# A change to a kernel

A Trainium2 kernel in Tile. Each change is traced through the code before it is run; then its result is given, and at the end why.

## The inputs

From the reference program:

~~~python
D_MODEL = 1024
BATCH = 1
SEQ = 2048
DEPTH = 1
DEC_BATCH = 1
DEC_SEQ = 4096
PAST_LEN = 128
HEAD_DIM = 64
MIX_W = D_MODEL
A_HEADS = 4
A_W = A_HEADS * HEAD_DIM
LORA = 64
B_HEADS = 4
B_W = B_HEADS * HEAD_DIM
DILATED_PAIRS = ((128, 1), (512, 4), (2048, 16))
C_HEADS = 8
C_KV_HEADS = 2
C_QW = C_HEADS * HEAD_DIM
C_KVW = C_KV_HEADS * HEAD_DIM
C_RADIUS = 128
ROPE_THETA = 10000.0
RMS_EPS = 1e-5
HEADNORM_EPS = 64e-5
NEG_INF = -1e30
SHIFT_SPLITS = (A_W, A_W, A_W, LORA, LORA, LORA, LORA)
TSHIFT_W = sum(SHIFT_SPLITS)
REST_SPLITS = (A_W, B_W, B_W, B_W, B_W, C_QW, C_KVW, C_KVW, C_QW)
IN_W = TSHIFT_W + sum(REST_SPLITS)
kernel_name = "hybrid_bidir_rwkv7_dilated_swa_encoder"
_drawn_inputs = setup_inputs
def setup_inputs(seed: int = 0) -> dict:
    key = jax.random.key(seed)
    ks = jax.random.split(key, 20)
    nrm = jax.random.normal
    f32 = jnp.float32
    return {
        "x_prompt": nrm(ks[0], (BATCH, SEQ, D_MODEL), f32),
        "x_sample": nrm(ks[1], (DEC_BATCH, DEC_SEQ, D_MODEL), f32),
        "norm_g": 1.0 + 0.1 * nrm(ks[2], (DEPTH, D_MODEL), f32),
        "w_in": nrm(ks[3], (DEPTH, D_MODEL, IN_W), f32) * D_MODEL ** -0.5,
        "tshift_mu": jax.random.uniform(ks[4], (DEPTH, TSHIFT_W), f32),
        "rwkv_w0": -2.0 + nrm(ks[5], (DEPTH, 2, A_W), f32),
        "rwkv_w2": 0.1 * nrm(ks[6], (DEPTH, 2, LORA, A_W), f32),
        "rwkv_a0": 0.5 * nrm(ks[7], (DEPTH, 2, A_W), f32),
        "rwkv_a2": 0.1 * nrm(ks[8], (DEPTH, 2, LORA, A_W), f32),
        "rwkv_k_k": 0.85 + 0.05 * nrm(ks[9], (DEPTH, A_W), f32),
        "rwkv_k_a": 1.0 + 0.05 * nrm(ks[10], (DEPTH, A_W), f32),
        "rwkv_r_k": 0.1 * nrm(ks[11], (DEPTH, A_HEADS, HEAD_DIM), f32),
        "ln_x_w": 1.0 + 0.1 * nrm(ks[12], (DEPTH, A_W), f32),
        "ln_x_b": 0.01 * nrm(ks[13], (DEPTH, A_W), f32),
        "attn_sink": 0.5 * nrm(ks[14], (DEPTH, C_HEADS), f32),
        "w_out": nrm(ks[15], (DEPTH, MIX_W, D_MODEL), f32) * MIX_W ** -0.5,
        "final_g": 1.0 + 0.1 * nrm(ks[16], (D_MODEL,), f32),
    }
def setup_inputs(seed=0):
    import zlib
    import numpy as np
    out = dict(_drawn_inputs(seed))
    spreads = {}
    factors = {'rwkv_w2': 2.828,
     'rwkv_k_k': 200.0,
     'rwkv_k_a': 2.923,
     'ln_x_b': 8.0,
     'attn_sink': 104.382}
    for name, (base, spread) in spreads.items():
        noise = np.random.default_rng([zlib.crc32(name.encode()), seed]).standard_normal(out[name].shape)
        drawn = base * np.exp(spread * noise) if base else spread * noise
        out[name] = __import__('jax').numpy.asarray(drawn.astype(out[name].dtype))
    for name, factor in factors.items():
        out[name] = (out[name] * factor).astype(out[name].dtype)
    return out
~~~

## The kernel

This version passes the check below. Parts that the changes do not touch are left out, as marked.

~~~python
import math
import concourse.bass as bass
import concourse.tile as tile
from concourse import mybir
from concourse.masks import make_identity
F32 = mybir.dt.float32
F32R = mybir.dt.float32r
F16 = mybir.dt.float16
I32 = mybir.dt.int32
AF = mybir.ActivationFunctionType
ALU = mybir.AluOpType
AX = mybir.AxisListType
PSUM = bass.MemoryType.PSUM
DRAM = bass.MemoryType.DRAM
D = 1024
NK = 8
BLK = 512
# ... lines 18 to 20 left out
def rotating(*engines):
    state = [0]
# ... lines 23 to 27 left out
def load_split(env, pool, psp, stage, src, ncol, fs, dest, gvec, extra=0, ptag="ps", done=None, quick=False):
    nc = env.nc
    ng = (ncol + 511) // 512
    for g in range(ng):
        c0, c1 = g * 512, min(ncol, g * 512 + 512)
        n = c1 - c0
        hi, lo = dest(g, n)
        w = stage()
        for half in range(2):
# ... lines 37 to 44 left out
        nc.vector.tensor_reduce(m1, mx, axis=AX.X, op=ALU.max, apply_absolute_value=True)
# ... lines 46 to 75 left out
def norm_xhat(env, sq, b, pool, psp, out, quick=False):
    nc = env.nc
    nm = f"{sq.n}{b}"
    tok = slice(b * BLK, (b + 1) * BLK)
    rs = pool.tile([128, BLK], F32, tag="rs", name=f"rs{nm}", bufs=1)
    xs = []
    acc = rs
    for k in range(NK):
        xs.append(env.xpool.tile([128, BLK], F32, tag="xt", name=f"xt{nm}{k}", bufs=8))
        env.dma().dma_start(xs[k], sq.xT[128 * k:128 * k + 128, tok]) if quick else \
            nc.sync.dma_start(xs[k], sq.xT[128 * k:128 * k + 128, tok])
        s = acc if k == 0 else pool.tile([128, BLK], F32, tag="tmp", name=f"sq{nm}{k}", bufs=6)
# ... lines 88 to 91 left out
    ps = psp.tile([128, BLK], F32, tag="ps", name=f"pss{nm}")
# ... lines 93 to 99 left out
    ps = psp.tile([128, BLK], F32, tag="ps", name=f"psr{nm}")
# ... lines 101 to 113 left out
def split_xhat(env, pool, xt, rs, k, nm, nx, out, place=None, later=False):
# ... lines 115 to 126 left out
def load_xhat(env, sq, b, pool, nx, n, xpool=None, place=None):
    nc = env.nc
    nm = f"{sq.n}{b}"
# ... lines 130 to 154 left out
    g0 = pool.tile([128, n], F32, tag="tmp", name="g0" + nm, bufs=env.ntmp)
    nc.scalar.activation(g0, ps, AF.Copy, scale=half)
    th = pool.tile([128, n], F32, tag="tmp", name="gth" + nm, bufs=env.ntmp)
    nc.scalar.activation(th, g0, AF.Tanh)
    nc.vector.scalar_tensor_tensor(out, th, 1.0, g0, op0=ALU.add, op1=ALU.mult)
def rope(env, pool, t1, t2, cos, sin, nm, out=None):
    nc = env.nc
    P, n = t1.shape
    m = [pool.tile([128, n], F32, tag="tmp", name=f"rp{i}{nm}", bufs=env.ntmp) for i in range(4)]
# ... lines 164 to 172 left out
def lora_weights(env, W, pool, psp):
# ... lines 174 to 177 left out
        w = pool.tile([128, 2, 256], F32, tag="tmp", name="lora" + n, bufs=env.ntmp)
# ... lines 179 to 183 left out
    pt = psp.tile([128, BLK], F32, tag="ps", name="lora_pt")
# ... lines 185 to 199 left out
    pb = psp.tile([128, BLK], F32, tag="ps", name="lora_pb")
# ... lines 201 to 206 left out
    env.ls, env.li = q[:, 1:3], q[:, 3:5]
    env.l2 = []
    sa = pool.tile([128, 1], F32, tag="lsa", name="lora_sa", bufs=1)
    nc.vector.tensor_copy(sa, pb[:, 1:2])
    for i, w in enumerate(ws):
        hi, lo = (pool.tile([128, 2, 256], F16, tag="tmp", name=f"l2{i}{x}", bufs=env.ntmp) for x in "hl")
        sc = sa if i else q[:, 0:1]
        nc.scalar.activation(hi, w, AF.Copy, scale=sc)
        nc.vector.scalar_tensor_tensor(lo, w, sc, hi, op0=ALU.mult, op1=ALU.subtract)
        env.l2.append([env.dp.tile([128, 2, 256], F16, name=f"l2d{i}{x}") for x in "hl"])
# ... lines 217 to 219 left out
def weight_factors(env, name, ncol):
    W = Env()
# ... lines 222 to 229 left out
def split_ahead(env, W, pool, psp):
    nc = env.nc
    def dest(g, n):
        hi = env.wbuf[:, 16384:20480].rearrange("p (k e) -> p k e", k=NK)
        return [t[:, :, :n] for t in (hi, pool.tile([128, NK, 512], F16, tag="wd", name=f"wd{g}{W.name}", bufs=1))]
    def done(g, hi, lo):
        n = hi.shape[2]
        W.dram.append([env.dp.tile([128, NK, n], F16, name=f"wdr{i}{g}{W.name}") for i in range(2)])
# ... lines 238 to 245 left out
    for g, dr in enumerate(W.dram):
        for t, d in zip((W.h, W.l), dr):
            env.nc.sync.dma_start(t[:, :, 512 * g:512 * g + d.shape[2]], d)
def stage1(env, seqs):
    nc, tc = env.nc, env.tc
    with tc.tile_pool(name="s1st", bufs=2, reuse_waits="tile") as st, \
            tc.tile_pool(name="s1x", bufs=8, reuse_waits="tile") as env.xpool, \
            tc.tile_pool(name="s1w", bufs=1, reuse_waits="tile") as wp, \
            tc.tile_pool(name="s1a", bufs=4, space=PSUM, reuse_waits="tile") as acc, \
            tc.tile_pool(name="s1b", bufs=4, space=PSUM, reuse_waits="tile") as psp:
        W = weight_factors(env, "w_a", COLS_A)
        W.h = wp.tile([128, NK, COLS_A], F16, name="wh_a")
        W.l = wp.tile([128, NK, COLS_A], F16, name="wl_a")
        env.WB, env.WC = weight_factors(env, "w_b", COLS_B), weight_factors(env, "w_c", COLS_C)
        with tc.tile_pool(name="s1", bufs=2, reuse_waits="tile") as pool, tc.tile_pool(name="s1o", bufs=1, reuse_waits="tile") as op:
# ... lines 261 to 275 left out
            N = len(blocks)
# ... lines 277 to 332 left out
def shift_a(env, sq, b, raw, pool, op, psp):
    nc = env.nc
    nm = f"{sq.n}{b}"
# ... lines 336 to 338 left out
    lh = op.tile([128, 2, BLK // RB, 2, RB], F16, tag="vtok", name="lh" + nm)
    lh = lh[:, 0], lh[:, 1]
    rw = op.tile([128, 16, 64], F32, tag="rw", name=f"rw{nm}")
    for e in (2, 3, 4, 5, 0, 1, 6, 7):
        t = pool.tile([128, BLK], F32, tag="tmp", name=f"sht{nm}{e}", bufs=6)
        nc.gpsimd.tensor_tensor(t, raw[:, e, 0:BLK], raw[:, e, 2:BLK + 2], ALU.add)
        u = pool.tile([128, BLK], F32, tag="tmp", name=f"shu{nm}{e}", bufs=6)
        nc.scalar.activation(u, raw[:, e, 1:BLK + 1], AF.Copy, scale=env.mu1[:, e:e + 1])
        d = v[:, e - 4] if e in (4, 5) else op.tile([128, BLK], F32, tag="sho", name=f"sho{nm}{e}", bufs=2)
        nc.vector.scalar_tensor_tensor(d, t, env.mu2[:, e:e + 1], u, op0=ALU.mult, op1=ALU.add)
        if e == 6:
            nc.scalar.activation(d, d, AF.Tanh)
        if e >= 6:
            nc.scalar.activation(lh[0][:, :, e - 6, :], r4(d), AF.Copy, scale=env.ls[:, e - 6:e - 5])
            nc.vector.scalar_tensor_tensor(lh[1][:, :, e - 6, :], r4(d), env.ls[:, e - 6:e - 5], lh[0][:, :, e - 6, :],
                                           op0=ALU.mult, op1=ALU.subtract)
        elif e not in (4, 5):
            nc.sync.dma_start(sq.RKX[b][:, e], d)
        if e in (2, 3):
            i = e - 2
            kr = op.tile([128, BLK], F32, tag=f"kr{i}", name=f"kr{nm}{i}")
            nc.vector.tensor_scalar(kr, d, env.kk[:, i:i + 1], None, op0=ALU.mult)
            krs.append(kr)
            s = rw.rearrange("p h o -> p (h o)")[:, BLK * i:BLK * i + BLK]
            nc.scalar.activation(s, kr, AF.Square)
            sqs.append(s)
    for dr in range(2):
# ... lines 366 to 368 left out
    pss = psp.tile([128, BLK], F32, tag="ps", name=f"kss{nm}")
# ... lines 370 to 378 left out
    nc.scalar.activation(rw, rn[:, 1].rearrange("p (h o) -> p h o", o=1).to_broadcast([128, 16, 64]), AF.Copy)
    vt = op.tile([128, 4, 256], F32, tag="vtok", name="vt" + nm)
    for t in range(4):
        ps = psp.tile([128, BLK], F32, tag="ps", name=f"vp{nm}{t}")
        for i in range(2):
            nc.tensor.transpose(ps[:, 128 * i:128 * i + 128], v[:, i, 128 * t:128 * t + 128], env.ident)
# ... lines 385 to 387 left out
    for i in range(2):
        ps = psp.tile([128, BLK], F32, tag="ps", name=f"kp{nm}{i}")
        for t in range(4):
            j = 4 * t + 2 * i
            nc.tensor.transpose(ps[:, 128 * t:128 * t + 128], rw[:, j:j + 2].rearrange("p h o -> p (h o)"), env.ident)
        nc.vector.scalar_tensor_tensor(krs[i], krs[i], -1.0, ps, op0=ALU.mult, op1=ALU.mult)
        nc.sync.dma_start(sq.RKX[b][:, 4 + i], krs[i])
CH = 64
RB = 128
RATIO = (7, 7, 1)
FIRST = 3
ATM = (0, 1)
THP = 0
ARP = 0
PRE = 3
NC = RB // CH
def rwkv_consts(env, pool):
# ... lines 405 to 413 stand in the diff
    nc.vector.tensor_scalar(h[:, 4:8], env.a0, 0.5, None, op0=ALU.mult)
    env.w0h, env.a0h = h[:, 0:4], h[:, 4:8]
    q = pool.tile([128, 4], F32, name="kaq")
    nc.vector.tensor_scalar(q[:, 0:2], env.ka, 0.5, None, op0=ALU.mult)
    nc.vector.tensor_scalar(q[:, 2:4], env.ka, -0.5, 1.0, op0=ALU.mult, op1=ALU.add)
    env.ka1, env.ka2 = q[:, 0:2], q[:, 2:4]
    env.rkb = []
    for hp in range(2):
        t = pool.tile([128, 2], F32, name=f"rkb{hp}")
        nc.vector.tensor_tensor(t, env.bones[:, 0:128:64], env.rk[:, hp:hp + 1].to_broadcast([128, 2]), ALU.mult)
        env.rkb.append(t)
    def const(name, shape, dt=F32):
        t = pool.tile(shape, dt, name=name + "_sb")
        nc.sync.dma_start(t, I[name])
        return t
    env.atm = const("atmask", [128, 2, 2, 128], F16)
    env.lvm = const("lvmask", [128, 2, 5, 64], F16)
# ... lines 431 to 436 stand in the diff
    nc.vector.memset(sm[:, 1, :, 63:64], 0.0)
    env.scanm = sm.rearrange("p d c t -> p d (c t)")
def rwkv_prep(env, sq, dr, b, P):
    nc = env.nc
    nm = f"{sq.n}{dr}{b}"
    ld = P.ld.tile([128, 6, RB], F32, tag=f"ld{dr}", name="ld" + nm)
    lr = P.ld.tile([128, 2, RB], F16, tag=f"lr{dr}", name="lr" + nm)
    nc.sync.dma_start(lr, sq.LH[dr][b * RB // BLK][:, b % (BLK // RB)])
    nc.sync.dma_start(ld, sq.RKX[b * RB // BLK][:, :, b * RB % BLK:b * RB % BLK + RB])
# ... lines 446 to 452 stand in the diff
        tmp = lambda t: P.tmp.tile([128, RB], F32, tag=f"tmp{dr}", name=t + n, bufs=6)
        r, k, kk = ld[:, hp], ld[:, 2 + hp], ld[:, 4 + hp]
        ar = P.out.tile([128, NC, 2, CH], F32, tag=f"ar{dr}{hp}", name="ar" + n, bufs=3)
        bk = P.out.tile([128, NC, 2, CH], F32, tag=f"bk{dr}{hp}", name="bk" + n, bufs=2)
        pw = P.ps.tile([128, BLK], F32, tag="big", name="pw" + n)
# ... lines 458 to 464 stand in the diff
        nc.scalar.activation(ta, pw[:, RB:2 * RB], AF.Tanh, scale=env.li[:, 1:2], bias=env.a0h[:, j:j + 1])
        (nc.gpsimd if THP else nc.vector).tensor_scalar(th, th, 1.0, None, op0=ALU.add)
        cs = tmp("cs")
        m = env.scanm[:, dr, :RB]
        if dr == 0:
            nc.vector.tensor_tensor_scan(cs, m, th, 0.0, op0=ALU.mult, op1=ALU.add)
        else:
            nc.vector.tensor_tensor_scan(cs[:, ::-1], m[:, ::-1], th[:, ::-1], 0.0, op0=ALU.mult, op1=ALU.add)
        yield
        e2 = P.tmp.tile([128, NC, CH + 1], F32, tag=f"e2{dr}", name="e2" + n)
        o = 1 - dr
        nc.gpsimd.memset(e2[:, :, CH * dr:CH * dr + 1], 1.0)
        incl, excl = e2[:, :, o:o + CH], e2[:, :, dr:dr + CH]
        nc.scalar.activation(incl, c3(cs), AF.Exp, scale=-0.5 * EXP_C)
        e3 = tmp("e3")
        nc.scalar.activation(e3, cs, AF.Exp, scale=0.5 * EXP_C)
# ... lines 481 to 492 stand in the diff
        G.AR.append(ar)
        G.BK.append(bk)
        yield
    G.rks = rks
    return G
def rwkv_bonus(env, sq, dr, b, G, P):
# ... lines 499 to 514 stand in the diff
    Q.BT = P.grp.tile([128, 2, 2, 128], F32, tag=f"bt{dr}", name="bt" + nm)
    Q.VZ = []
# ... lines 517 to 533 stand in the diff
        else:
# ... lines 535 to 542 stand in the diff
    inv = lambda n: P.pi.tile([128, 4, 128], F32, tag=f"inv{dr}", name=n + nm)
    u3 = lambda x: x.rearrange("p (o t) -> p o t", o=1).to_broadcast([128, 4, 128])
    TU = P.tmp.tile([128, 2, 4, 128], F16, tag=f"TU{dr}", name="TU" + nm, bufs=1)
    M0 = P.tmp.tile([128, 4, 128], F16, tag=f"R{dr}", name="M0" + nm, bufs=1)
    nc.gpsimd.tensor_tensor(M0, NH, u3(env.lvm0[:, dr]), ALU.mult)
    pz = inv("pz")
    nc.tensor.matmul(pz, env.id16, u3(env.id16), start=True, stop=False, skip_group_check=True)
    for u in range(4):
        nc.tensor.matmul(pz[:, u, :], M0[:, u, :], env.id16, start=False, stop=True, skip_group_check=True)
    nc.scalar.activation(TU[:, 0], pz, AF.Copy)
    nc.gpsimd.tensor_tensor(TU[:, 1], M0, u3(env.id16), ALU.add)
    pxv = P.ps.tile([128, 4, CH], F32, tag="big", name="pxv" + nm)
# ... lines 555 to 565 stand in the diff
        w = 1 << i
        runs = lambda t, o: t.rearrange("p u (n a w) -> p u n a w", a=2, w=w)[:, :, :, o // w, :]
        oT, oU = (0, w) if dr == 0 else (w, 0)
        z4 = inv(f"pz{i}").rearrange("p u t -> p (u t)")[:, 0:256].rearrange("p (u t) -> p u t", u=4)
        for u in range(4):
            nc.tensor.matmul(z4[:, u, :], NH[:, u, :], half_runs(TU[:, 0, u, :], oT, w), start=True, stop=True)
        Z = P.zz[dr][:, i - 1]
        nc.vector.tensor_tensor(runs(Z, oT), z4.rearrange("p u (n w) -> p u n w", w=w),
                                env.lvm[:, dr, i - 1].rearrange("p (o n w) -> p o n w", o=1, w=w).to_broadcast([128, 4, 64 // w, w]),
                                ALU.mult)
        if i == 5:
            for j in range(2):
                for x, o in ((0, oU), (1, oT)):
                    d = 64 * j + o
                    nc.gpsimd.tensor_copy(TC[half[j], x, :, o:o + 32], TU[half[j], x, :, d:d + 32])
# ... lines 581 to 586 left out
        if i < 5:
            tu = pair(TU, 4, 128, [[2 * w, 256 // w], [1, w]])
            nc.vector.tensor_tensor(tu, tu, pt.rearrange("p a u (n w) -> p a (u n) w", w=w), ALU.add)
        else:
            for j in range(2):
                nc.vector.tensor_tensor(pair(TC[half[j]], 4, 64, [[64, 4], [1, 32]]),
                                        pair(TU[half[j], :, :, half[j]], 4, 128, [[128, 4], [1, 32]]),
                                        pt[half[j], :, :, 32 * j:32 * j + 32], ALU.add)
        yield
        if i == 2:
            pt = P.ps.tile([128, 2, 2, 128], F32, tag="big", name="pT" + nm)
            for hp in range(2):
                for c in range(2):
                    nc.tensor.transpose(pt[:, hp, c, :], f1(G.BK[hp][:, c]), env.ident)
# ... lines 601 to 617 stand in the diff
    nc = env.nc
# ... lines 619 to 655 stand in the diff
    scaled, ready = [], []
    def scale():
        for sq, n, b in steps:
            G = yield from rwkv_prep(env, sq, dr, b, P)
            rwkv_bonus(env, sq, dr, b, G, P)
            scaled.append(G)
            yield
    def invert():
        for sq, n, b in steps:
            G = scaled.pop(0)
            Q = yield from rwkv_group(env, sq, dr, b, G, P)
            ready.append((G, Q))
            yield
    first, second = scale(), invert()
# ... lines 670 to 675 left out
            next(first, 0)
    busy = [False]
    S = None
    for sq, n, b in steps:
        while not ready:
            prepare()
            yield
# ... lines 683 to 690 stand in the diff
            rwkv_chunk(env, sq, dr, b, c, S, G, Q, yt, P)
            yield
            for _ in range(10):
# ... lines 694 to 703 stand in the diff
    while gens:
        for g in list(gens):
            for _ in range(g[1]):
                try:
                    next(g[0])
                except StopIteration:
                    gens.remove(g)
                    break
def rwkv_post_load(env, sq, dr, b, P):
    nc = env.nc
    nm = f"{sq.n}{b}"
# ... lines 715 to 730 stand in the diff
    h3 = lambda a: a.rearrange("p c (h v) -> p (c h) v", v=64)
    bc = lambda a: a.rearrange("p (h o) -> p h o", o=1).to_broadcast([128, 2 * NC, 64])
    rb = lambda a: a.rearrange("p (o e) -> p o e", o=1).to_broadcast([128, NC, 128])
    nc.gpsimd.tensor_tensor(yf, yf, yb, ALU.add)
    st = P.post.tile([128, 3, 2 * NC], F32, tag=f"st{dr}", name="st" + nm)
    nc.vector.tensor_reduce(st[:, 0], h3(yf), axis=AX.X, op=ALU.add)
    nc.vector.tensor_scalar(st[:, 0], st[:, 0], 1.0 / 64, None, op0=ALU.mult)
    nc.vector.tensor_tensor(h3(yf), h3(yf), bc(st[:, 0]), ALU.subtract)
    nc.scalar.activation(yb, yf, AF.Square)
# ... lines 740 to 746 stand in the diff
    nc.gpsimd.tensor_tensor(v, v, rb(env.lnb), ALU.add)
    nc.vector.tensor_tensor(yf, yf, v, ALU.add)
    ps = P.ps.tile([128, NC, 2, CH], F32, tag="big", name=f"rp{nm}")
    for c in range(NC):
        nc.tensor.transpose(ps[:, c].rearrange("p a t -> p (a t)"), yf[:, c], env.ident)
    g4 = ga.rearrange("p a (c t) -> p a c t", t=CH)
    nc.vector.tensor_tensor(g4, g4, ps.rearrange("p c a t -> p a c t"), ALU.mult)
    nc.sync.dma_start(sq.MIX[:, 0:2, b * RB:(b + 1) * RB], ga)
def stage_rwkv(env, seqs, other=()):
    nc, tc = env.nc, env.tc
    P = env.P = Env()
    with tc.tile_pool(name="rwc", bufs=1, reuse_waits="tile") as cpool, tc.tile_pool(name="rws", bufs=2, reuse_waits="tile") as P.state, \
            tc.tile_pool(name="rwld", bufs=1, reuse_waits="tile") as P.ld, \
            tc.tile_pool(name="rwo", bufs=2, reuse_waits="tile") as P.out, tc.tile_pool(name="rwg", bufs=2, reuse_waits="tile") as P.grp, \
            tc.tile_pool(name="rwt", bufs=2, reuse_waits="tile") as P.tmp, tc.tile_pool(name="rwp", bufs=1, reuse_waits="tile") as P.post, \
            tc.tile_pool(name="rwpb", bufs=2, space=PSUM, reuse_waits="tile") as P.ps, \
            tc.tile_pool(name="rwpi", bufs=1, space=PSUM, reuse_waits="tile") as P.pi, \
            tc.tile_pool(name="rwpc", bufs=1, space=PSUM, reuse_waits="tile") as P.pc:
# ... lines 765 to 769 left out
        env.lnw = cpool.tile([128, 128], F32, name="lnw_sb")
        env.lnb = cpool.tile([128, 128], F32, name="lnb_sb")
        for t, n in ((env.lnw, "lnw"), (env.lnb, "lnb")):
            for hp in range(2):
                nc.sync.dma_start(t[64 * hp:64 * hp + 64], env.I[n][:, 128 * hp:128 * hp + 128].to_broadcast([64, 128]))
        P.nn = []
        for i in range(4):
            P.nn.append([cpool.tile([128, 4, 128], F16, name=f"N{j}{i}_sb") for j in "HL"])
            for t in P.nn[-1]:
                nc.vector.memset(t.bitcast(F32), 0.0)
        P.nn = [P.nn[0:2], P.nn[2:4]]
        P.zz = [cpool.tile([128, 5, 4, 128], F16, name=f"Z{i}_sb") for i in range(2)]
# ... lines 782 to 787 left out
PB = 256
def c_project(env, seqs, W, pool, acc):
# ... lines 790 to 792 left out
    for n, (sq, b) in enumerate(steps):
        xh, xl = nxt
        nm = f"c{sq.n}{b}"
        tok = slice(b * PB, (b + 1) * PB)
        t = lambda tag, n_: pool.tile([128, PB], F32, tag=tag, name=n_ + nm, bufs=1)
# ... lines 798 to 803 left out
        for g in range(2):
            ts = []
            for half in range(2):
                ps = proj(2 * g + half)
                ts.append(t(f"t{half}", f"q{half}{g}"))
                nc.scalar.activation(ts[half], ps, AF.Copy, scale=W.f8[:, 0:1])
# ... lines 810 to 813 left out
        ps = proj(4)
# ... lines 815 to 817 left out
        for half, o in enumerate(rope(env, pool, t1[:64], t2[:64], cs[:64, 0], cs[:64, 1], "k" + nm)):
# ... lines 819 to 836 left out
def b_project(env, seqs, W, pool, acc):
# ... lines 838 to 840 left out
    for n, (sq, b) in enumerate(steps):
        xh, xl = nxt
        nm = f"b{sq.n}{b}"
# ... lines 844 to 850 left out
        for i in range(2):
            ts = []
            for half in range(2):
                ps = proj(2 * i + half)
                ts.append(pool.tile([128, PB], F32, tag=f"t{half}", name=f"q{i}{half}{nm}", bufs=1))
# ... lines 856 to 874 left out
def c_attend(env, sq, P):
# ... lines 876 to 881 left out
        nm = f"{sq.n}{b}"
# ... lines 883 to 926 left out
        ps = P.ps.tile([128, BLK], F32, tag="s", name=f"s{h}{u.nm}")
# ... lines 928 to 934 left out
    def turn(w, h):
        u = units[w]
        n = 128 * u.nk
        pp = P.pt.tile([128, BLK], F32, tag="t", name=f"ct{h}{u.nm}")
# ... lines 939 to 966 left out
    def finish(w):
# ... lines 968 to 973 left out
        pp = P.ps.tile([128, 4, 128], F32, tag="s", name=f"py{sq.n}{qt}")
# ... lines 975 to 982 left out
    env.ntmp = 4
# ... lines 984 to 991 left out
    T = sq.T
    nm = f"{sq.n}{h}"
# ... lines 994 to 1011 left out
def b_values(env, sq, h, br, d, P):
# ... lines 1013 to 1021 left out
    for run in runs:
        while run:
# ... lines 1024 to 1026 left out
            at = len(place)
# ... lines 1028 to 1039 left out
    nm = f"{sq.n}{h}{br}"
# ... lines 1041 to 1050 left out
        ps = P.ps.tile([128, 2, 256], F32, tag="s", name=f"bs{nm}{a}")
# ... lines 1052 to 1100 left out
    nm = f"{sq.n}{b}"
# ... lines 1102 to 1138 left out
        ps = psp.tile([128, BLK], F32, tag="s", name=f"bty{nm}{i}")
# ... lines 1140 to 1149 left out
    sq = seqs[n]
# ... lines 1151 to 1153 left out
    if (sq.n, 0) not in P.loads:
# ... lines 1155 to 1157 left out
        P.loads[sq.n, 0] = first, b_values(env, sq, 0, BORD[0], DILS[BORD[0]], P)
# ... lines 1159 to 1216 left out
def stage_attend(env, seqs):
    nc, tc = env.nc, env.tc
    P = Env()
    tmax = max(sq.T for sq in seqs)
    with tc.tile_pool(name="bx", bufs=1, reuse_waits="tile") as xp, tc.tile_pool(name="bv", bufs=2, reuse_waits="tile") as P.v, \
            tc.tile_pool(name="bc", bufs=1, reuse_waits="tile") as cp, tc.tile_pool(name="bs", bufs=2, reuse_waits="tile") as P.s, \
            tc.tile_pool(name="cx", bufs=1, reuse_waits="tile") as P.cx, tc.tile_pool(name="c2", bufs=2, reuse_waits="tile") as P.c2, \
            tc.tile_pool(name="cp", bufs=6, reuse_waits="tile") as P.cp, \
            tc.tile_pool(name="bo", bufs=3, reuse_waits="tile") as P.o, tc.tile_pool(name="bp", bufs=3, reuse_waits="tile") as P.p, \
            tc.tile_pool(name="cst", bufs=3, reuse_waits="tile") as P.cst, \
            tc.tile_pool(name="aps", bufs=3, space=PSUM, reuse_waits="tile") as P.ps, \
            tc.tile_pool(name="apt", bufs=2, space=PSUM, reuse_waits="tile") as P.pt, \
            tc.tile_pool(name="bpo", bufs=2, space=PSUM, reuse_waits="tile") as P.po, \
            tc.tile_pool(name="co", bufs=1, space=PSUM, reuse_waits="tile") as P.co:
        P.tmax, P.heads, P.loads = tmax, {}, {}
        P.qk = [xp.tile([128, tmax], F32R, name=f"b{t}_sb") for t in ("q", "kh", "kl")]
        env.bmask = cp.tile([128, 3, 256], F32, name="bmask_sb")
        nc.sync.dma_start(env.bmask, env.I["bmask"])
        env.band = cp.tile([128, 384], F32, name="band_sb")
        nc.sync.dma_start(env.band, env.I["band"])
        env.nsink = cp.tile([128, 8], F32, name="nsink_sb")
        nc.sync.dma_start(env.nsink, env.I["sink"].to_broadcast([128, 8]))
        nc.vector.tensor_scalar(env.nsink, env.nsink, -1.0, None, op0=ALU.mult)
        with tc.tile_pool(name="bca", bufs=1, reuse_waits="tile") as cmb:
# ... lines 1241 to 1245 left out
    nm = f"{sq.n}{b}"
# ... lines 1247 to 1254 left out
def out_block(env, sq, b, mh, ml, groups, P):
    nc = env.nc
    nm = f"{sq.n}{b}"
    for group in groups:
        xs, pss = {}, {}
        for t in group:
            xs[t] = P.ox.tile([128, D], F32, tag="x", name=f"x{nm}{t}")
# ... lines 1262 to 1278 left out
            sqr = P.ox.tile([128, D], F32, tag="sq", name=f"sq{nm}{t}", bufs=2)
# ... lines 1280 to 1286 left out
def stage_out(env, seqs):
    nc, tc = env.nc, env.tc
    P = Env()
    with tc.tile_pool(name="omx", bufs=1, reuse_waits="tile") as P.mx, tc.tile_pool(name="ox", bufs=4, reuse_waits="tile") as P.ox, \
            tc.tile_pool(name="ow", bufs=1, reuse_waits="tile") as wp, tc.tile_pool(name="om", bufs=2, reuse_waits="tile") as P.m, \
            tc.tile_pool(name="bcm", bufs=1, reuse_waits="tile") as cmb, \
            tc.tile_pool(name="ops", bufs=6, space=PSUM, reuse_waits="tile") as P.ps, tc.tile_pool(name="cps", bufs=2, space=PSUM, reuse_waits="tile") as cps:
        blocks = [(sq, b) for sq in seqs for b in range(sq.T // BLK)]
        P.wh = wp.tile([128, NK, D], F32R, name="woh")
        P.wl = wp.tile([128, NK, D], F32R, name="wol")
        P.fg = wp.tile([128, D], F32, name="fg_sb")
        loads = out_load(env, *blocks[0], P)
        for i, k in enumerate(OUT_K):
            w = P.ox.tile([128, D], F32, tag="x", name=f"wo{k}")
            nc.sync.dma_start(w, env.I["w_o"][128 * k:128 * k + 128])
            nc.scalar.activation(P.wh[:, k], w, AF.Copy)
            nc.vector.tensor_tensor(P.wl[:, k], w, P.wh[:, k].bitcast(F32), ALU.subtract)
# ... lines 1304 to 1306 left out
        nc.sync.dma_start(P.fg, env.I["fg"].to_broadcast([128, D]))
        ahead = 3
        for n, (sq, b) in enumerate(blocks):
# ... lines 1310 to 1317 left out
        self.n, self.T, self.xT, self.x, self.y = n, T, xT, x, y
def setup(tc, ctx, I, seqs):
    env = Env()
    nc = tc.nc
    env.nc, env.tc, env.I = nc, tc, I
    env.dma = rotating(nc.sync, nc.scalar)
    env.ntmp = 6
    cp = env.cp = ctx.enter_context(tc.tile_pool(name="const", bufs=1))
    dp = env.dp = ctx.enter_context(tc.tile_pool(name="dram", bufs=1, space=DRAM))
    def const(name, shape, src):
        t = cp.tile(shape, F32, name=name)
        nc.sync.dma_start(t, src)
        return t
    env.ident = const("ident_sb", [128, 128], I["ident"])
    env.bones = const("bones_sb", [128, 128], I["bones"])
    env.ones = cp.tile([128, 128], F32, name="ones_sb")
    nc.vector.memset(env.ones, 1.0)
    env.mhalf = cp.tile([128, 16], F32, name="mhalf_sb")
    nc.vector.memset(env.mhalf, -0.5)
    pv = const("pv_sb", [128, 30], I["pv"])
    env.normg, env.mu = pv[:, 0:8], pv[:, 8:16]
    env.w0, env.a0, env.kk, env.ka, env.rk = pv[:, 16:20], pv[:, 20:24], pv[:, 24:26], pv[:, 26:28], pv[:, 28:30]
    env.mu1 = cp.tile([128, 8], F32, name="mu1_sb")
    nc.vector.tensor_scalar(env.mu1, env.mu, -1.0, 1.0, op0=ALU.mult, op1=ALU.add)
    env.mu2 = cp.tile([128, 8], F32, name="mu2_sb")
    nc.vector.tensor_scalar(env.mu2, env.mu, 0.5, None, op0=ALU.mult)
    for sq in seqs:
        T, nb, n = sq.T, sq.T // BLK, sq.n
        sq.half_done = set()
        sq.RS = dp.tile([1, T], F32, name="RS" + n)
        sq.RKX = [dp.tile([128, 6, BLK], F32, name=f"RKX{n}{b}") for b in range(nb)]
        sq.LH = [[dp.tile([128, BLK // RB, 2, RB], F16, name=f"LH{n}{d}{b}") for b in range(nb)] for d in range(2)]
        sq.VT = dp.tile([T, 256], F32, name="VT" + n)
        sq.VB = dp.tile([T, 256], F32, name="VB" + n)
        sq.GA = [dp.tile([128, 2, BLK], F32, name=f"GA{n}{b}") for b in range(nb)]
# ... lines 1353 to 1359 stand in the diff
        sq.VC = dp.tile([T, 128], F32, name="VC" + n)
        sq.GC = dp.tile([128, 4, T], F32, name="GC" + n)
        sq.MIX = dp.tile([128, 8, T], F32, name="MIX" + n)
    return env
def host_inputs(inputs):
    import numpy as np
    f = lambda a: np.ascontiguousarray(np.asarray(a))
    out = {}
    W = f(inputs["w_in"])[0]
# ... lines 1369 to 1385 left out
    out["pv"] = f(np.concatenate([cols(inputs["norm_g"]), cols(inputs["tshift_mu"]), cols(inputs["rwkv_w0"]),
                                  cols(inputs["rwkv_a0"]), cols(inputs["rwkv_k_k"]), cols(inputs["rwkv_k_a"]),
                                  cols(inputs["rwkv_r_k"])], axis=1))
# ... lines 1389 to 1394 left out
    rows = r(0, 512)
    for g in range(4):
        rows += r(512 + 64 * g, 64) + r(512 + 64 * (g + 4), 64)
    out["w_o"] = f(wo[rows])
    out["ident"] = np.eye(128, dtype=np.float32)
    bo = np.zeros((128, 128), np.float32)
    bo[:64, :64] = bo[64:, 64:] = 1
    out["bones"] = bo
    tmax = max(inputs["x_prompt"].shape[1], inputs["x_sample"].shape[1])
    inv = (10000.0 ** (-np.arange(0, 64, 2) / 64)).astype(np.float32)
    ang = (np.arange(tmax, dtype=np.float32)[:, None] * inv[None]).astype(np.float32)
    ang = ang.astype(np.float64)
    cs = np.stack([np.cos(ang), np.sin(ang)]).astype(np.float32)
    out["cossin"] = f(np.tile(cs.transpose(2, 0, 1), (4, 1, 1)))
    p = np.arange(64)
    lt, le = p[:, None] < p[None, :], p[:, None] <= p[None, :]
    atm = np.zeros((128, 2, 2, 128), np.float16)
# ... lines 1412 to 1418 stand in the diff
        w = 1 << i
        m = ((p[:, None] // (2 * w)) == (p[None, :] // (2 * w))) & ((p[:, None] // w) % 2 == 1) & ((p[None, :] // w) % 2 == 0)
        lv[:, 0, i], lv[:, 1, i] = np.tile(m, (2, 1)), np.tile(m.T, (2, 1))
    lvb = np.zeros((128, 2, 6, 128), np.float16)
    lvb[:64, :, :, :64], lvb[64:, :, :, 64:] = lv[:64], lv[64:]
    lvc = np.zeros((128, 2, 5, 64), np.float16)
    p = np.arange(128)
# ... lines 1426 to 1430 left out
    j = np.arange(384)[None] - np.arange(128)[:, None]
    out["band"] = np.where((j >= 0) & (j <= 256), 0, 1e30).astype(np.float32)
    j = np.arange(256)[None] - np.arange(128)[:, None]
    out["bmask"] = f(np.stack([np.where(np.abs(j - o) <= 64, 0, 1e30) for o in (0, 64, 128)], axis=1).astype(np.float32))
    return out
def trunk(tc, I, outs, lens):
    from contextlib import ExitStack
    with ExitStack() as ctx:
        seqs = [Seq(n, T, I["xT_" + n], I["x_" + n], y) for n, T, y in zip("ps", lens, outs)]
        env = setup(tc, ctx, I, seqs)
        with tc.tile_pool(name="wbuf", bufs=1, reuse_waits="tile") as wp:
            env.wbuf = wp.tile([128, 2 * NK * COLS_C], F16, name="wbuf")
# ... lines 1443 to 1445 left out
            with tc.tile_pool(name="pacc", bufs=2, space=PSUM, reuse_waits="tile") as acc, \
                    tc.tile_pool(name="proj", bufs=1, reuse_waits="tile") as pool:
# ... lines 1448 to 1450 left out
def kernel(**inputs):
    import numpy as np
# ... lines 1453 to 1458 left out
    outs = [nc.dram_tensor("out_" + n, (T, D), F32, kind="ExternalOutput").ap() for n, T in zip("ps", lens)]
# ... lines 1460 to 1462 left out
    return tuple(np.asarray(r.results[0]["out_" + n])[None] for n in "ps")
~~~

## The check

Each version is built for the chip and then run in the instruction-level simulator with its race detector on. The run must end, and the outputs must be finite and agree with the reference within bounds. A version can fail by a data race, a semaphore race, a deadlock, NaN or inf, wrong values, a read of memory that it has not written, or a refusal by the build. The simulator fills memory that was never written with NaN and refuses most reads of bytes that still belong to an earlier tile. Tile gives a tile its slot at its first write; tiles of one tag take their slots in the order in which the code first writes them, while other ready work may be reordered; a deadlock over slots is found when the kernel is built.

## Change 1, to the kernel above

~~~diff
--- before.py
+++ after.py
@@ -405,9 +405,11 @@
     nc, I = env.nc, env.I
     l2 = []
     for i, d in enumerate(env.l2):
-        l2.append([pool.tile([128, 2, 256], F16, name=f"l2s{i}{x}") for x in "hl"])
-        for t, x in zip(l2[-1], d):
-            nc.sync.dma_start(t, x)
+        hi, lo = (pool.tile([128, 2, 256], F16, name=f"l2s{i}{x}") for x in "hl")
+        l2.append((hi, lo))
+        nc.sync.dma_start(hi, d[0])
+        nc.vector.memset(lo[64:], 0.0)
+        nc.sync.dma_start(lo[:64], d[1][:64])
     env.l2 = l2
     h = pool.tile([128, 8], F32, name="w0a0h")
     nc.vector.tensor_scalar(h[:, 0:4], env.w0, 0.5, None, op0=ALU.mult)
@@ -431,6 +433,8 @@
     env.lvm0 = const("lvmask0", [128, 2, 128], F16)
     env.id16 = pool.tile([128, 128], F16, name="id16_sb")
     nc.vector.tensor_copy(env.id16, env.ident)
+    env.nid16 = pool.tile([128, 128], F16, name="nid16_sb")
+    nc.vector.tensor_scalar(env.nid16, env.ident, -1.0, None, op0=ALU.mult)
     sm = pool.tile([128, 2, NC, 64], F32, name="scanm")
     nc.vector.memset(sm, 1.0)
     nc.vector.memset(sm[:, 0, :, 0:1], 0.0)
@@ -446,7 +450,7 @@
     G = Env()
     G.AR, G.BK, rks = [], [], []
     G.dec = P.out.tile([128, 2, NC], F32, tag=f"dec{dr}", name="dec" + nm, bufs=3)
-    G.bon = P.out.tile([128, NC, 2], F32, tag=f"bon{dr}", name="bon" + nm, bufs=3)
+    G.bon = P.out.tile([128, 4], F32, tag=f"bon{dr}", name="bon" + nm, bufs=3)
     c3 = lambda x: x.rearrange("p (c t) -> p c t", t=CH)
     for hp in range(2):
         n = f"{nm}{hp}"
@@ -458,7 +462,7 @@
         for i in range(2):
             hi, lo = (x[:, dr, 128 * hp:128 * hp + 128] for x in env.l2[i])
             nc.tensor.matmul(pw[:, RB * i:RB * i + RB], hi, lr[:, i], start=True, stop=False)
-            nc.tensor.matmul(pw[:, RB * i:RB * i + RB], lo[:64], lr[:64, i], start=False, stop=True)
+            nc.tensor.matmul(pw[:, RB * i:RB * i + RB], lo, lr[:, i], start=False, stop=True)
         th, ta = tmp("th"), tmp("ta")
         j = 2 * dr + hp
         nc.scalar.activation(th, pw[:, :RB], AF.Tanh, scale=env.li[:, 0:1], bias=env.w0h[:, j:j + 1])
@@ -481,12 +485,12 @@
         nc.scalar.activation(G.dec[:, hp, :], e2[:, :, CH * o], AF.Copy)
         q = tmp("q")
         nc.scalar.activation(q, ta, AF.Identity, scale=env.ka1[:, hp:hp + 1], bias=env.ka2[:, hp:hp + 1])
-        (nc.gpsimd if ARP else nc.vector).tensor_tensor(ar[:, :, hp, :], c3(kk), excl, ALU.mult)
-        nc.gpsimd.tensor_tensor(ar[:, :, 1 - hp, :], c3(r), incl, ALU.mult)
+        (nc.gpsimd if ARP else nc.vector).tensor_tensor(ar[:, :, 1 - hp, :], c3(kk), excl, ALU.mult)
+        nc.gpsimd.tensor_tensor(ar[:, :, hp, :], c3(r), incl, ALU.mult)
         nc.vector.tensor_tensor(q, k, q, ALU.mult)
         nc.vector.scalar_tensor_tensor(ta, ta, 1.0, kk, op0=ALU.add, op1=ALU.mult)
-        nc.vector.scalar_tensor_tensor(bk[:, :, hp, :], c3(ta), -0.5, c3(e3), op0=ALU.mult, op1=ALU.mult)
-        nc.vector.tensor_tensor(bk[:, :, 1 - hp, :], c3(q), c3(e3), ALU.mult)
+        nc.vector.scalar_tensor_tensor(bk[:, :, 1 - hp, :], c3(ta), -0.5, c3(e3), op0=ALU.mult, op1=ALU.mult)
+        nc.vector.tensor_tensor(bk[:, :, hp, :], c3(q), c3(e3), ALU.mult)
         rk = P.tmp.tile([128, RB], F32, tag=f"rk{dr}", name="rk" + n, bufs=2)
         nc.gpsimd.tensor_tensor(rk, q, r, ALU.mult)
         rks.append(rk)
@@ -499,16 +503,16 @@
     nc = env.nc
     ps = P.ps.tile([128, BLK], F32, tag="big", name=f"pbon{sq.n}{dr}{b}")
     for hp in range(2):
-        for c in range(NC):
-            nc.tensor.matmul(ps[64 * hp:64 * hp + 64, 2 * c:2 * c + 2], G.rks[hp][:, CH * c:CH * c + CH], env.rkb[hp],
-                             start=True, stop=True)
-    nc.scalar.activation(G.bon.rearrange("p c h -> p (c h)"), ps[:, 0:2 * NC], AF.Copy)
+        nc.tensor.matmul(ps[:, 2 * hp:2 * hp + 2], G.rks[hp], env.rkb[hp], start=True, stop=True)
+    nc.scalar.activation(G.bon, ps[:, 0:4], AF.Copy)
+    nc.sync.dma_start(sq.BON[dr][b], G.bon)
 def half_runs(x, o, w):
     return x.rearrange("p (n a w) -> p n a w", a=2, w=w)[:, :, o // w, :]
 def rwkv_group(env, sq, dr, b, G, P):
     nc = env.nc
     nm = f"{sq.n}{dr}{b}"
     half = [slice(0, 64), slice(64, 128)]
+    at_half = [half[1], half[0]]
     Q = Env()
     f1 = lambda x: x.rearrange("p a t -> p (a t)")
     NH, NL = P.nn[dr][b % 2]
@@ -517,17 +521,17 @@
     for hp in range(2):
         vz = P.grp.tile([128, 2, 2, CH], F32, tag=f"vz{dr}{hp}", name=f"vz{hp}{nm}")
         t0 = b * RB
-        nc.sync.dma_start(vz[half[1 - hp]].rearrange("p c h v -> p c (h v)"),
+        nc.sync.dma_start(vz[half[hp]].rearrange("p c h v -> p c (h v)"),
                           sq.VT[t0:t0 + 2 * CH, 128 * hp:128 * hp + 128].rearrange("(c p) e -> p c e", p=CH))
         Q.VZ.append(vz)
-    at = Q.AT = P.grp.tile([128, 2, 2, 2, 128], F32, tag=f"at{dr}", name="at" + nm)
-    pa = [P.ps.tile([128, 2, 2, 128], F32, tag="big", name=f"pA{h}{nm}") for h in range(2)]
+    at = Q.AT = P.grp.tile([128, 2, 2, 4, 64], F32, tag=f"at{dr}", name="at" + nm)
+    pa = [P.ps.tile([128, 2, 4, 64], F32, tag="big", name=f"pA{h}{nm}") for h in range(2)]
     for hp in range(2):
         for c in range(2):
             for h in range(2):
-                nc.tensor.matmul(pa[h][:, hp, c, :], f1(G.BK[hp][half[h], c]), f1(G.AR[hp][half[h], c]), start=True, stop=True)
+                nc.tensor.matmul(pa[h][:, c, hp::2, :], f1(G.BK[hp][half[h], c]), f1(G.AR[hp][half[h], c]), start=True, stop=True)
     for h in range(2):
-        mask = env.atm[:, dr].rearrange("p (a o) t -> p a o t", o=1).to_broadcast([128, 2, 2, 128])
+        mask = env.atm[:, dr].rearrange("p (o a) t -> p o (a t)", o=1).to_broadcast([128, 2, 256]).rearrange("p c (k t) -> p c k t", k=4)
         if h in ATM:
             nc.scalar.activation(at[:, h], pa[h], AF.Copy)
             nc.gpsimd.tensor_tensor(at[:, h], at[:, h], mask, ALU.mult)
@@ -535,8 +539,8 @@
             nc.vector.tensor_tensor(at[:, h], pa[h], mask, ALU.mult)
     u4 = lambda x: x.rearrange("p (h c) t -> p h c t", c=2)
     for hp in range(2):
-        rows = half[hp]
-        src = at[rows, :, hp, :, rows]
+        rows = at_half[hp]
+        src = at[rows, :, :, 2 - hp, :]
         nc.scalar.activation(u4(NH[rows, :, rows]), src, AF.Copy)
         nc.gpsimd.tensor_tensor(u4(NL[rows, :, rows]), src, u4(NH[rows, :, rows]), ALU.subtract)
     yield
@@ -555,11 +559,13 @@
     for h in range(2):
         for c in range(2):
             for hp in range(2):
-                kr = half[1 - hp]
-                nc.tensor.matmul(pxv[half[hp], 2 * h + c, :], at[kr, h, hp, c, half[hp]], Q.VZ[hp][kr, c, h, :],
+                kr = half[hp]
+                nc.tensor.matmul(pxv[at_half[hp], 2 * h + c, :], at[kr, h, c, 2 - hp, :], Q.VZ[hp][kr, c, h, :],
                                  start=True, stop=True)
     Q.XV = P.grp.tile([128, 4, CH], F32, tag=f"xv{dr}", name="xv" + nm)
     nc.scalar.activation(Q.XV, pxv, AF.Copy)
+    for hp in range(2):
+        nc.gpsimd.memset(at[half[hp], :, :, 2 - hp, :], 0.0)
     yield
     TC = P.tmp.tile([128, 2, 4, CH], F16, tag=f"TC{dr}", name="TC" + nm, bufs=1)
     for i in range(1, 6):
@@ -601,17 +607,19 @@
             nc.scalar.activation(Q.BT, pt, AF.Copy)
             yield
     pr = inv("pr").rearrange("p u t -> p (u t)").rearrange("p (a u t) -> p a u t", a=2, u=4)
+    nc.tensor.matmul(pr[:, 0].rearrange("p u t -> p (u t)"), env.nid16, TC[:, 0].rearrange("p u t -> p (u t)"),
+                     start=True, stop=False, skip_group_check=True)
     for u in range(4):
         for i, n_ in enumerate((NH, NL)):
-            nc.tensor.matmul(pr[:, 0, u, :], n_[:, u, :], TC[:, 0, u, :], start=(i == 0), stop=(i == 1))
-    R = P.tmp.tile([128, 4, 128], F16, tag=f"R{dr}", name="R" + nm, bufs=1)
-    nc.vector.tensor_tensor(R[:, :, 0:64], pr[:, 0], TC[:, 0], ALU.subtract)
+            nc.tensor.matmul(pr[:, 0, u, :], n_[:, u, :], TC[:, 0, u, :], start=False, stop=(i == 1), skip_group_check=True)
+    R = M0
+    nc.vector.tensor_copy(R[half[0], :, half[0]], pr[half[0], 0])
+    nc.scalar.activation(R[half[1], :, half[1]], pr[half[1], 0], AF.Copy)
     yield
     for u in range(4):
-        for rows in half:
-            nc.tensor.matmul(pr[rows, 1, u, :], R[rows, u, 0:64], TC[rows, 1, u, :], start=True, stop=True)
-    Q.U = P.grp.tile([128, 4, CH], F32, tag=f"U{dr}", name="U" + nm)
-    nc.vector.scalar_tensor_tensor(Q.U, TC[:, 1], 2.0, pr[:, 1], op0=ALU.mult, op1=ALU.add)
+        nc.tensor.matmul(pr[:, 1, u, :], R[:, u, :], TC[:, 1, u, :], start=True, stop=True, skip_group_check=True)
+    for rows, i in ((half[0], 0), (half[1], 1)):
+        nc.vector.scalar_tensor_tensor(at[rows, :, :, 1 + i, :].rearrange("p h c t -> p (h c) t"), TC[rows, 1], 2.0, pr[rows, 1], op0=ALU.mult, op1=ALU.add)
     yield
     return Q
 def rwkv_chunk(env, sq, dr, b, c, S, G, Q, yt, P):
@@ -619,37 +627,34 @@
     nm = f"{sq.n}{dr}{b}_{c}"
     half = [slice(0, 64), slice(64, 128)]
     f1 = lambda x: x.rearrange("p a t -> p (a t)")
+    S, A = S
     pch = P.pc.tile([128, 4, 128], F32, tag=f"ch{dr}", name="pch" + nm)
-    px, ps, pp, py = pch[:, 0], pch[:, 1], pch[:, 2].rearrange("p (a v) -> p a v", a=2), pch[:, 3]
+    pxy, ps, pp = pch[:, 0:2], pch[:, 2], pch[:, 3].rearrange("p (a v) -> p a v", a=2)
     for hp in range(2):
-        nc.tensor.matmul(px[half[hp]], G.AR[hp][:, c, hp, :], S[:, hp, :], start=True, stop=True)
-    S2 = P.state.tile([128, 2, 128], F32, tag=f"D{dr}", name="D" + nm)
+        nc.tensor.matmul(pxy[:, hp], f1(G.AR[hp][:, c]), S[:, hp, :], start=(hp == 0), stop=False, skip_group_check=True)
+    xs = P.tmp.tile([128, 2, 64], F32, tag=f"xs{dr}", name="xs" + nm)
     for hp in range(2):
-        nc.scalar.activation(S2[:, hp], S[:, hp], AF.Copy, scale=G.dec[:, hp, c:c + 1])
-    xs = P.tmp.tile([128, 2, 64], F32, tag=f"xs{dr}", name="xs" + nm)
-    nc.vector.tensor_tensor(xs, px.rearrange("p (h v) -> p h v", v=64), Q.XV[:, c::2, :], ALU.add)
+        rows = half[1 - hp]
+        nc.vector.tensor_tensor(xs[rows], pxy[rows, hp].rearrange("p (h v) -> p h v", v=64), Q.XV[rows, c::2, :], ALU.add)
+    for h in range(2):
+        nc.tensor.matmul(ps[:, 64 * h:64 * h + 64], f1(Q.AT[:, h, c, 1:3, :]), xs[:, h, :], start=False, stop=True, skip_group_check=True)
+    nc.vector.tensor_copy(f1(Q.VZ[0][half[1], c]), ps[half[1]])
+    nc.scalar.activation(f1(Q.VZ[1][half[0], c]), ps[half[0]], AF.Copy)
+    for hp in range(2):
+        for h in range(2):
+            nc.tensor.matmul(pp[half[h], hp], Q.BT[:, hp, c, half[h]], Q.VZ[hp][:, c, h, :], start=False, stop=True,
+                             skip_group_check=True)
     for h in range(2):
         for hp in range(2):
-            nc.tensor.matmul(ps[half[hp], 64 * h:64 * h + 64], Q.U[half[hp], 2 * h + c, :], xs[half[hp], h, :],
-                             start=True, stop=True)
-    nc.vector.tensor_copy(f1(Q.VZ[0][half[0], c]), ps[half[0]])
-    nc.scalar.activation(f1(Q.VZ[1][half[1], c]), ps[half[1]], AF.Copy)
-    for hp in range(2):
-        nc.tensor.matmul(py[half[hp], 0:128], G.AR[hp][:, c, 1 - hp, :], S[:, hp, :], start=True, stop=False,
-                         skip_group_check=True)
-    for h in range(2):
-        for hp in range(2):
-            nc.tensor.matmul(py[half[hp], 64 * h:64 * h + 64], Q.AT[:, h, hp, c, half[1 - hp]], Q.VZ[hp][:, c, h, :],
+            nc.tensor.matmul(pxy[half[hp], hp, 64 * h:64 * h + 64], Q.AT[:, h, c, 3 * hp, :], Q.VZ[hp][:, c, h, :],
                              start=False, stop=(h == 1), skip_group_check=True)
-    for hp in range(2):
-        for h in range(2):
-            nc.tensor.matmul(pp[half[h], hp], Q.BT[:, hp, c, half[h]], Q.VZ[hp][:, c, h, :], start=True, stop=True)
     for h in range(2):
         d = slice(64 * h, 64 * h + 64)
-        for hp in range(2):
-            nc.vector.scalar_tensor_tensor(S[half[h], hp, d], pp[half[h], hp], G.dec[half[h], hp, c:c + 1], S2[half[h], hp, d],
-                                           op0=ALU.mult, op1=ALU.add)
-    nc.scalar.activation(yt[:, c, :], py[:, 0:128], AF.Copy)
+        nc.vector.tensor_tensor(A[half[h], :, d], pp[half[h]], S[half[h], :, d], ALU.add)
+    for hp in range(2):
+        nc.scalar.activation(S[:, hp], A[:, hp], AF.Copy, scale=G.dec[:, hp, c:c + 1])
+    for hp in range(2):
+        nc.scalar.activation(yt[half[hp], c, :], pxy[half[hp], hp], AF.Copy)
 def rwkv_chain(env, seqs, dr, P):
     nc = env.nc
     steps = [(sq, n, n if dr == 0 else sq.T // RB - 1 - n) for sq in seqs for n in range(sq.T // RB)]
@@ -683,8 +688,9 @@
         G, Q = ready.pop(0)
         nm = f"{sq.n}{dr}{b}"
         if n == 0:
-            S = P.state.tile([128, 2, 128], F32, tag=f"S{dr}", name=f"S{sq.n}{dr}")
-            nc.vector.memset(S, 0.0)
+            S = [P.state.tile([128, 2, 128], F32, tag=f"{x}{dr}", name=f"{x}{sq.n}{dr}") for x in "SA"]
+            for x in S:
+                nc.vector.memset(x, 0.0)
         yt = P.out.tile([128, NC, 128], F32, tag=f"yt{dr}", name="yt" + nm)
         pre = rwkv_post_load(env, sq, dr, b, P) if b in sq.half_done else None
         for c in ((0, 1) if dr == 0 else (1, 0)):
@@ -694,10 +700,9 @@
                 prepare()
                 yield
         if b in sq.half_done:
-            rwkv_post(env, sq, dr, b, yt, G.bon, pre or rwkv_post_load(env, sq, dr, b, P), P)
+            rwkv_post(env, sq, dr, b, yt, pre or rwkv_post_load(env, sq, dr, b, P), P)
         else:
             nc.sync.dma_start(sq.Y[b], yt)
-            nc.sync.dma_start(sq.BON[b], G.bon)
             sq.half_done.add(b)
 def run_all(gens, steps=None):
     gens = list(zip(gens, steps or [1] * 9))
@@ -715,16 +720,18 @@
     t0 = b * RB
     yf = P.post.tile([128, NC, 128], F32, tag=f"yf{dr}", name="yf" + nm)
     v = P.post.tile([128, NC, 128], F32, tag=f"v{dr}", name="pv" + nm)
-    bo = P.post.tile([128, 2 * NC], F32, tag=f"bo{dr}", name="bo" + nm)
+    bo = P.post.tile([128, 2, NC, 2], F32, tag=f"bo{dr}", name="bo" + nm)
     ga = P.post.tile([128, 2, RB], F32, tag=f"ga{dr}", name="ga" + nm)
     nc.sync.dma_start(yf, sq.Y[b])
     for hp in range(2):
         nc.sync.dma_start(v[64 * hp:64 * hp + 64],
                           sq.VT[t0:t0 + RB, 128 * hp:128 * hp + 128].rearrange("(c p) e -> p c e", p=CH))
-    nc.sync.dma_start(bo, sq.BON[b].rearrange("p c h -> p (c h)"))
+    for d in range(2):
+        for hp in range(2):
+            nc.sync.dma_start(bo[64 * hp:64 * hp + 64, d], sq.BON[d][b][:, 2 * hp:2 * hp + 2].rearrange("(c p) h -> p c h", p=CH))
     nc.sync.dma_start(ga, sq.GA[b * RB // BLK][:, :, b * RB % BLK:b * RB % BLK + RB])
     return yf, v, bo, ga
-def rwkv_post(env, sq, dr, b, yb, bon, pre, P):
+def rwkv_post(env, sq, dr, b, yb, pre, P):
     nc = env.nc
     nm = f"{sq.n}{b}"
     yf, v, bo, ga = pre
@@ -740,7 +747,9 @@
     nc.vector.tensor_reduce(st[:, 1], h3(yb), axis=AX.X, op=ALU.add)
     nc.vector.tensor_scalar(st[:, 1], st[:, 1], 1.0 / 64, 64e-5, op0=ALU.mult, op1=ALU.add)
     nc.gpsimd.tensor_tensor(st[:, 2], st[:, 1], env.mhalf[:, 0:2 * NC], ALU.pow)
-    nc.gpsimd.tensor_tensor(bo, bo, bon.rearrange("p c h -> p (c h)"), ALU.add)
+    bo = [bo[:, d].rearrange("p c h -> p (c h)") for d in range(2)]
+    nc.gpsimd.tensor_tensor(bo[0], bo[0], bo[1], ALU.add)
+    bo = bo[0]
     nc.vector.tensor_tensor(h3(yf), h3(yf), bc(st[:, 2]), ALU.mult)
     nc.gpsimd.tensor_tensor(h3(v), h3(v), bc(bo), ALU.mult)
     nc.vector.tensor_tensor(yf, yf, rb(env.lnw), ALU.mult)
@@ -1353,7 +1362,7 @@
         sq.GB = dp.tile([128, 2, T], F32, name="GB" + n)
         sq.QKB = dp.tile([2, 4, 2, 32, T], F32, name="QKB" + n)
         sq.Y = [dp.tile([128, NC, 128], F32, name=f"Y{n}{b}") for b in range(T // RB)]
-        sq.BON = [dp.tile([128, NC, 2], F32, name=f"BON{n}{b}") for b in range(T // RB)]
+        sq.BON = [[dp.tile([128, 4], F32, name=f"BON{n}{d}{b}") for b in range(T // RB)] for d in range(2)]
         sq.OB = [[dp.tile([T, 66], F32, name=f"OB{n}{i}{h}") for h in range(4)] for i in range(3)]
         sq.QC = dp.tile([8, 2, 32, T], F32, name="QC" + n)
         sq.KC = dp.tile([2, 2, 32, T], F32, name="KC" + n)
@@ -1412,7 +1421,7 @@
     for d in range(2):
         a, c = (lt, le) if d == 0 else (lt.T, le.T)
         for hp in range(2):
-            atm[:, d, hp] = np.tile(np.concatenate([a, c] if hp == 0 else [c, a], axis=1), (2, 1))
+            atm[:, d, hp] = np.tile(np.concatenate([c, a] if hp == 0 else [a, c], axis=1), (2, 1))
     out["atmask"] = atm
     lv = np.zeros((128, 2, 6, 64), np.float32)
     for i in range(6):
~~~

### Trace

1. Hunks in order.
 - `rwkv_consts`: `l2s{i}h` loaded whole; `l2s{i}l` zeroed on rows 64.. and loaded on rows 0..63.
 - New const `nid16` [128,128] F16.
 - `G.bon` becomes [128,4], same tag and bufs.
 - `lo` matmul goes from K=64 to K=128.
 - `ar` and `bk` swap their two 64-column positions.
 - `rwkv_bonus`: one matmul per hp, DMA to `BON[dr][b]`.
 - `rwkv_group`: `vz` rows, `at` [128,2,2,4,64], `pa`, mask view, `NH` rows, `pxv`, a zeroing memset, `pr`, `R = M0`, U written into `at`; tag `U` gone.
 - `rwkv_chunk`: one bank `pch` under a single start flag; states S and A; tag `D` gone.
 - `rwkv_chain`: S/A allocation, BON DMA removed. Post: `bo` [128,2,NC,2]. `setup`: BON per direction. Host: atmask order.

2. Low half of the lora weights. Could rows 64..127 bring unwritten bytes into `nc.tensor.matmul(pw[...], lo, lr[:, i], ...)`? `nc.vector.memset(lo[64:], 0.0)` and the DMA to `lo[:64]` cover all 128 rows. `lr` is loaded whole and the `hi` matmul already contracts all its rows, so the extra products are zero times finite. Value unchanged.

3. Positions. hp=0: `ar` position 0 holds r·incl, position 1 kk·excl; `bk` position 0 holds k, position 1 b. hp=1: `ar` 0 = a, 1 = r; `bk` 0 = b, 1 = k. `pa[h][:, c, hp::2, :]` puts hp=0 at k=0 (r) and k=2 (a), hp=1 at k=1 (a) and k=3 (r). PSUM rows 0..63 are k for hp=0 and b for hp=1; rows 64..127 the reverse.
 Each `pa[h]` is 2·4·64·4 = 2048 bytes, one bank. Each matmul starts its own group; start clears bits, not data, so earlier blocks survive. Only row half h feeds bank h.

4. Mask. New atmask hp 0 is `[c, a]`, hp 1 `[a, c]`; flattened to k=0..3 that is le, lt, lt, le. Columns are r, a, a, r, so inclusive masks meet r and strict masks meet a. The view `p (o a) t -> p o (a t)`, 2·128 = 256 = 4·64, has matching counts.

5. N and XV. hp=0 takes `at[half1, :, :, 2, :]`, which is b×a; hp=1 takes `at[half0, :, :, 1, :]`, also b×a. They go to the diagonal blocks of `NH`/`NL`, u = 2h+c as before. `pxv` for hp=0 uses rows half0, k=2 (k×a) with `VZ[0][half0]`, loaded by the DMA to `half[hp]`; output half1. hp=1 mirrors this. Row tile 0 writes only quadrants 2 and 3, row tile 64 only 0 and 1, so the row tiles never share a bank × quadrant. Operands and rows agree.

6. The memset clears `at[half[hp], :, :, 2 - hp, :]`: half0 k=2 and half1 k=1, exactly what `pxv` read. It is coded after those matmuls, and Tile tracks the write-after-read. The b×a blocks are half1 k=2 and half0 k=1, untouched by it.

7. `pr`. The `nid16` matmul starts the bank and writes 256 columns over 128 partitions; the `NH`, `NL` matmuls with start=False add, giving N·TC0 − TC0, which the removed subtract computed. Could `R = M0` hold stale off-diagonal data for the full K=128 product? M0 is `NH` times a mask; `NH` off-diagonals come from `nc.vector.memset(t.bitcast(F32), 0.0)` and only diagonal blocks are rewritten. M0 off-diagonals are therefore zero, and both diagonal blocks are overwritten by the two copies. M0's former readers precede this and are tracked.
 The `pr[:, 1]` matmuls with start=True clear bits after `pr[:, 0]` is complete and read; data stays. Closed.

8. U: `at[rows, :, :, 1 + i, :]`, half0 to k=1, half1 to k=2. The `(h c)` merge has strides 512 and 256, legal. With step 6, `at[:, h, c, 1:3, :]` is block diagonal: k=1 is U on half0 and zero on half1, k=2 the reverse. Every byte has a writer.

9. Chunk bank: pxy columns 0..255, ps 256..383, pp 384..511, 512·4 = 2048 bytes. The hp=0 matmul has start=True over 128 output partitions, clearing all bits of the bank. hp=1, both ps and all four pp matmuls meet clear bits in their own columns and overwrite; the y matmuls meet set bits and add. Could another matmul be issued ahead of the start? Tile keeps two TensorE instructions of one bank in queue order, and the Trainium skill's TensorE page says matmuls complete in program order. No later start touches this bank in the chunk.

10. Reading unfinished groups: `xs` reads `pxy[half[1-hp], hp]`, columns with no stop=True. In the removed code, py columns 0..63 received only stop=False under `skip_group_check=True` and were then copied, in a version that passed. The Trainium skill's PSUM page allows a synchronised mid-group read. A refusal is not indicated.

11. Values. `pxy[half1, 0]` is a·S for hp=0, and XV for hp=0 lies in half1: match. ps half1 goes to `VZ[0][half1]`, ps half0 to `VZ[1][half0]`; v occupies the other halves. y for hp=0 uses k=0 (k×r, b×r) against (v, sa); hp=1 uses k=3 with (sa, v). BT rows follow `bk` order, so the state product agrees too. `yt[half[hp]]` takes the r rows.
 State: old dec·pp + dec·S; new A = pp + S, S = dec·A. A's cross-head blocks stay zero from the memset, so S's do too. Operands of the two-input vector instructions have at most one PSUM tensor.

12. S/A pool: `S, A = S` unpacks the list; each tag is taken once per sequence with bufs=2, so no third holder waits. Space falls by U and changes by 256 bytes for `nid16`.

13. Bonus: out rows are 128 tokens, columns 2hp..2hp+1. Load `[64hp.., d]` from `BON[d][b][:, 2hp:2hp+2]` as (c p) h → [64,2,2] matches old row 64hp+p, column (c,h). Is each BON written before its read? This chain's bonus is traced before its G is in `ready`; the other chain's precedes `half_done.add(b)`. Both writers precede `rwkv_post_load`, and Tile orders the DRAM tiles. Names differ since d is one digit.

14. Lookahead lines (670–675) are left out, but `at` was already held until y, and `bon` is released sooner.

15. No fault found. The riskiest new access is the start=False writes into ps and pp; the `start=(hp == 0)` matmul, covering all 128 partitions of the same bank, closes it. Next is the full-K use of `R`, closed by the zeroed `NH`. The forecast is a pass.

Verdict before the run: it passes the check (chance of passing: 88 in 100).

### Result

The version passed the check. It also gave the right result on a Trainium2 chip.

## Why change 1 passed

A near version produced NaN or inf:

~~~text
NonfiniteError: TUp00_7102 has 9 nonfinite elements, 0.10986328125%
~~~

From that version to this one:

~~~diff
--- before.py
+++ after.py
@@ -530,5 +530,5 @@
         for c in range(2):
             for h in range(2):
-                nc.tensor.matmul(pa[h][:, c, 1 - hp::2, :], f1(G.BK[hp][half[h], c]), f1(G.AR[hp][half[h], c]), start=True, stop=True)
+                nc.tensor.matmul(pa[h][:, c, hp::2, :], f1(G.BK[hp][half[h], c]), f1(G.AR[hp][half[h], c]), start=True, stop=True)
     for h in range(2):
         mask = env.atm[:, dr].rearrange("p (o a) t -> p o (a t)", o=1).to_broadcast([128, 2, 256]).rearrange("p c (k t) -> p c k t", k=4)
@@ -632,5 +632,5 @@
     pxy, ps, pp = pch[:, 0:2], pch[:, 2], pch[:, 3].rearrange("p (a v) -> p a v", a=2)
     for hp in range(2):
-        nc.tensor.matmul(pxy[:, hp], f1(G.AR[hp][:, c]), S[:, hp, :], start=True, stop=False, skip_group_check=True)
+        nc.tensor.matmul(pxy[:, hp], f1(G.AR[hp][:, c]), S[:, hp, :], start=(hp == 0), stop=False, skip_group_check=True)
     xs = P.tmp.tile([128, 2, 64], F32, tag=f"xs{dr}", name="xs" + nm)
     for hp in range(2):
@@ -638,10 +638,10 @@
         nc.vector.tensor_tensor(xs[rows], pxy[rows, hp].rearrange("p (h v) -> p h v", v=64), Q.XV[rows, c::2, :], ALU.add)
     for h in range(2):
-        nc.tensor.matmul(ps[:, 64 * h:64 * h + 64], f1(Q.AT[:, h, c, 1:3, :]), xs[:, h, :], start=True, stop=True, skip_group_check=True)
+        nc.tensor.matmul(ps[:, 64 * h:64 * h + 64], f1(Q.AT[:, h, c, 1:3, :]), xs[:, h, :], start=False, stop=True, skip_group_check=True)
     nc.vector.tensor_copy(f1(Q.VZ[0][half[1], c]), ps[half[1]])
     nc.scalar.activation(f1(Q.VZ[1][half[0], c]), ps[half[0]], AF.Copy)
     for hp in range(2):
         for h in range(2):
-            nc.tensor.matmul(pp[half[h], hp], Q.BT[:, hp, c, half[h]], Q.VZ[hp][:, c, h, :], start=True, stop=True,
+            nc.tensor.matmul(pp[half[h], hp], Q.BT[:, hp, c, half[h]], Q.VZ[hp][:, c, h, :], start=False, stop=True,
                              skip_group_check=True)
     for h in range(2):
~~~

The new layout could most easily break where `pa` is filled, since the mask, `NH`, `pxv` and the y matmul all read it by fixed k. `pa[h][:, c, hp::2, :]` puts hp=0's r, a at k=0, 2 and hp=1's a, r at k=1, 3. The host mask is then le, lt, lt, le, and `at[rows, :, :, 2 - hp, :]` picks b×a.

With `1 - hp::2` k=0..3 held a of hp=1, r of hp=0, r of hp=1, a of hp=0. `NH` for hp=0 then took k=2, rows `half[1]`: k×r of hp=1. The series in F16 `TU` likely overflowed; how it grew is not printed. The name `TUp00` is sequence p, direction 0, block 0, whose group runs before any chunk of its chain, so the differing start flags cannot be its cause.

Those flags guard a second place. By the Trainium skill's PSUM page a first matmul clears the bits of the whole bank on the quadrants it writes. `start=True` on hp=1 would leave the bits of `pxy[:, 0]` clear, on `ps` or `pp` those of all of `pxy`, and the y matmuls, which write only the r·S rows, would overwrite r·S there instead of adding: wrong values, not run alone. `start=(hp == 0)` and `start=False` keep the sum.

The trace in hindsight. The forecast was right. Step 3 decided it for the line behind the near message, with step 4 matching the mask order and step 5 the b×a blocks; step 9 closed the start flags. 

Recounted: `pa[h]` is 2·4·64·4 = 2048 bytes; `pch` is 512·4 = 2048; `at` strides are 512 and 256; `nid16` adds 128·2 = 256 bytes.

The result settles the full-row use of `R = M0` and the mid-group read in step 10. Step 14 rested partly on left-out scheduling lines; the build passed. Step 15 ranked the start flags riskiest, while the near run stopped earlier, at a read of `TU` behind the strided `pa` placement. The message's 9 elements at 0.10986328125% mean 8192 elements, the size of one `half_runs(TU[:, 0, u, :], oT, w)` operand or one `TU[half[j], x, :, d:d+32]` read.

To carry over. When a change permutes blocks inside a shared tile, tabulate which product lands at each index and compare it with the mask and every reader. When matmuls share a PSUM bank and a later one must add to columns written earlier, check that no start=True is issued in that bank on the same quadrants in between; blocks that nothing adds to, as in `pa`, may each start.
